# A change to a kernel

A Trainium2 kernel in Tile. Each change is traced through the code before it is run; then its result is given, and at the end why.

## The inputs

From the reference program:

~~~python
D_MODEL = 1024
BATCH = 1
SEQ = 256
DEPTH = 2
GRID_W = 64
CTX_LEN = 256
EPS = 1e-6
ROPE_BASE = 10000.0
ATTN_BLOCK = 128
A_HEADS = 4
A_DK = 128
A_DV = 128
A_WIDTH = A_HEADS * A_DK
HGRN_CHUNK = 16
B_HEADS = 4
B_HALF = 64
B_DV = 2 * B_HALF
B_WIDTH = B_HEADS * B_DV
EVEN_IN = 5 * A_WIDTH + 3 * B_WIDTH
C_HEADS = 16
C_KV_HEADS = 4
C_HEAD_DIM = 64
C_WINDOW = 128
ODD_IN = (C_HEADS + 2 * C_KV_HEADS) * C_HEAD_DIM
N_EXPERTS = 16
N_GROUPS = 4
EXPERTS_PER_GROUP = N_EXPERTS // N_GROUPS
TOP_K = 2
D_EXPERT = 1024
MOE_BLOCK = 128
N_EVEN = (DEPTH + 1) // 2
N_ODD = DEPTH // 2
F32 = jnp.float32
DEPTH_2 = 1
D_MIX = D_MODEL
ATTN_HEADS = 4
QK_NOPE_DIM = 128
QK_ROPE_DIM = 64
QK_HEAD_DIM = QK_NOPE_DIM + QK_ROPE_DIM
V_HEAD_DIM = 128
ATTN_WIDTH = ATTN_HEADS * V_HEAD_DIM
Q_LORA_RANK = 256
KV_LORA_RANK = 128
ROPE_THETA = 10000.0
Q_BLOCK = 128
LRU_WIDTH = D_MIX - ATTN_WIDTH
LRU_HEADS = 4
LRU_BLOCK = LRU_WIDTH // LRU_HEADS
CONV_WIDTH = 4
LRU_C = 8.0
D_FF_EXPERT = 256
def setup_inputs(seed=0):
    out = dict(first_inputs(seed))
    for name, value in second_inputs(seed + 1).items():
        if name != "x":
            out[name + "_2"] = value
    return out
def setup_inputs(seed=0):
    import zlib
    import numpy as np
    out = dict(_drawn_inputs(seed))
    spreads = {}
    factors = {'norm_mix_g': 2.769,
     'hgrn_lb_logits': 8.0,
     'hgrn_onorm_g': 4.229,
     'diff_subln_g': 3.317,
     'swa_sink': 64.0,
     'norm1_g_2': 3.122,
     'q_a_norm_2': 7.214,
     'kv_a_norm_2': 3.458,
     'q_norm_2': 8.0,
     'k_norm_2': 8.0,
     'lru_ba_2': 27.114,
     'lru_bx_2': 8.0,
     'attn_out_norm_2': 14.962,
     'lru_out_norm_2': 15.319,
     'b_router_group_2': 18.319,
     'b_router_expert_2': 27.913,
     'conv_b_2': 2.985,
     'norm2_g_2': 5.454}
    for name, (base, spread) in spreads.items():
        noise = np.random.default_rng([zlib.crc32(name.encode()), seed]).standard_normal(out[name].shape)
        drawn = base * np.exp(spread * noise) if base else spread * noise
        out[name] = __import__('jax').numpy.asarray(drawn.astype(out[name].dtype))
    for name, factor in factors.items():
        out[name] = (out[name] * factor).astype(out[name].dtype)
    return out
~~~

## The kernel

This version passes the check below. Parts that the changes do not touch are left out, as marked.

~~~python
import itertools
from contextlib import ExitStack
import numpy as np
import concourse.bass as bass
from concourse import mybir
from concourse.ap import AP
F32 = mybir.dt.float32
F32R = mybir.dt.float32r
BF16 = mybir.dt.bfloat16
I32 = mybir.dt.int32
U8 = mybir.dt.uint8
AF = mybir.ActivationFunctionType
ALU = mybir.AluOpType
AX = mybir.AxisListType
PSUM = bass.MemoryType.PSUM
DRAM = bass.MemoryType.DRAM
P = 128
D = 1024
KT = 8
# ... lines 20 to 30 left out
NVEC = 119, 176
NVR = 3
C_ID, C_TRI, C_SEL, C_GW, C_EW, C_TOK, C_E0 = 0, 128, 256, 258, 262, 294, 296
C_RK, C_LOW4, C_LOW8, C_ROW = 328, 344, 360, 424
NCST = 440
D_IOTA, D_SWA, D_CAUS, D_INV = 0, 512, 1024, 1152
D_HM, D_ROPE = 1184, 2208
NCS2 = 2848
PLAN = (96, 64, 96, 32) + (96, 64, 96, 64) + (96, 96, 64, 96) + (96, 64, 96, 64)
PLAN2 = (64,) * 12 + (32,) * 20
FIXED2 = 6
AHEAD = 4
# ... lines 43 to 48 stand in the diff
    p = np.arange(P)
    c[:, C_ID:C_ID + P] = np.eye(P)
    r = D_ROPE
    for m in range(P):
        b, q = divmod(m, 32)
        if q < 16:
            e[b * 32 + q + 16, r + m] = -1.0
        else:
            e[b * 32 + q - 16, r + m] = 1.0
    t = np.arange(256)
    half = 32
    inv = (1.0 / (np.float32(10000.0) ** (np.arange(0, half, 2, dtype=np.float32) / np.float32(half)))).astype(np.float32)
# ... lines 61 to 84 left out
    for rank, i in enumerate(place):
# ... lines 86 to 113 left out
class Columns:
    def __init__(self, x):
        self.t = [t.rearrange("p a d -> p (a d)").rearrange("p (k n) -> p k n", k=KT // 2) for t in x.t]
        self.shape = [P, KT, 512]
# ... lines 118 to 123 left out
class K:
    caps = (PLAN, 64, PLAN2)
    def __init__(self, tc, ins, out):
        self.tc, self.nc, self.I, self.out = tc, tc.nc, ins, out
        self.n = 0
        self.ac = {}
        self.nw2, self.nw4 = 10, 7
# ... lines 131 to 133 left out
    def t(self, pool, shape, tag, dt=F32, **kw):
        self.n += 1
        return pool.tile(list(shape), dt, name=f"{tag}_{self.n}", tag=tag, **kw)
    def pool(self, st, **kw):
        return st.enter_context(self.tc.tile_pool(**kw))
    def w2(self, pool, shape, dt=F32):
        return self.t(self.B or pool, shape, "w2", dt, bufs=self.nw2)
    def w4(self, pool, shape, dt=F32):
        return self.t(pool, shape, "w4", dt, bufs=self.nw4)
    def page(self, src, q=None):
        n = src.shape[2]
        m = 8 if n <= 256 else 4
        ws = []
        for i in range(0, KT, m):
            w = self.t(self.pg, [P, m, n], "pg")
            (q or self.nc.sync).dma_start(out=w, in_=src[:, i:i + m, :])
            ws.append(w)
        return Halves(ws)
    def setup(self, ctx, pages):
        tc, nc, I = self.tc, self.nc, self.I
        self.const = self.pool(ctx, name="const", bufs=1)
        self.pg = self.pool(ctx, name="pg", bufs=pages)
# ... lines 156 to 160 left out
        self.late = self.pool(ctx, name="late", bufs=1, reuse_waits="tile")
        self.xs = Tokens([self.const.tile([P, 2, D], F32, name="xs"), self.t(self.late, [P, 2, D], "pg")])
# ... lines 163 to 169 left out
    def vectors(self, ps, vr):
        nc = self.nc
        nc.scalar.dma_start(out=vr, in_=self.I["vecs"].rearrange("(a p) n -> p a n", a=NVR))
        tp = self.t(ps, [P, NVR, P], "tp")
# ... lines 174 to 179 left out
        self.st = self.const.tile([P, 2, KT, 32], F32, name="st")
        nc.vector.memset(self.st, 0.0)
        for i, (s, j) in enumerate(((0, 0), (0, 1), (1, 0))):
            nc.vector.tensor_tensor(out=self.st[:, s, :, j], in0=self.vc[:, i * 8:(i + 1) * 8],
                                    in1=sg[:, i * 8:(i + 1) * 8], op=ALU.mult)
    def ada_chunk(self, ps, which, j, parts):
        nc, I = self.nc, self.I
        w = I["ada_w"][which] if which < 2 else I["w_ada_2"]
        s = 0 if which < 2 else 1
        wt = self.page(w[j])
        pa = self.t(ps, [P, 512], "ad", bufs=1) if which == 2 and j >= 4 else self.t(ps, [P, 512], "mm")
        for kk in range(2):
            for g in range(4):
                k = g + 4 * kk
                nc.tensor.matmul(out=pa[32 * g:32 * g + 32, :], lhsT=self.st[:, s, k, :],
                                 rhs=wt[:, k, :], start=(kk == 0), stop=(kk == 1))
# ... lines 196 to 221 left out
    def as_row(self, ps, tag, which, v, who, row):
        nc = self.nc
        for half in range(2):
            pr = self.t(ps, [P, 512], tag)
# ... lines 226 to 243 left out
    def h_transposed(self, ps, pool, hT, tiles, acol, bcol, src=None):
# ... lines 245 to 275 left out
    def split(self, pool, w, tag, bufs, copy=None):
        nc = self.nc
        tags = [tag] * 2 if isinstance(tag, str) else tag
        bufs = [bufs] * 2 if isinstance(bufs, int) else bufs
# ... lines 280 to 331 left out
        tp = self.t(ps, [P, 4, P], "tp")
# ... lines 333 to 340 left out
    def hgrn_head(self, ps, A, hT, w, h, vt, yT):
# ... lines 342 to 366 left out
        nc.scalar.copy(out=Pm, in_=pd)
# ... lines 368 to 386 left out
        pg = self.proj_feat(ps, hT, w, 3 * P, 0, 512)
# ... lines 388 to 409 left out
        po = self.t(ps, [P, 4, P], "o", bufs=2)
# ... lines 411 to 421 left out
    def rope_t(self, ps, A, src, out):
        nc = self.nc
        pr = self.t(ps, [P, 256], "lv")
# ... lines 425 to 429 left out
    def diff_lambda(self):
# ... lines 431 to 433 left out
        pr = self.t(sm, [P, 2, 64], "dlp", bufs=1)
# ... lines 435 to 443 left out
    def diff_head(self, ps, A, hT, w, c0, h, vt, yT):
# ... lines 445 to 456 left out
        po = self.t(ps, [P, 4, P], "o", bufs=2)
        for ti in range(4):
            k0, nk = (0, 512) if ti < 2 else (256, 256)
            nt = nk // P
            pr, rc = [], []
            for m in range(2):
                sc = self.t(ps, [P, nk], "lv")
# ... lines 464 to 489 left out
    def out_proj(self, ps, A, yT, w, tiles, rows, layer, tmp=None, x0=None):
# ... lines 491 to 505 left out
    def end_B(self, st, n, name, h=True):
# ... lines 507 to 513 left out
        return self.pool(st, name=f"Y{name}", bufs=1, side="right", reuse_waits="tile")
# ... lines 515 to 522 left out
        nc, I = self.nc, self.I
# ... lines 524 to 554 left out
    def router(self, ps, A, layer, t):
        nc = self.nc
        x, w = self.xs[:, t, :], t // 2
        xT = self.w4(A, [P, KT, P])
        junk = self.w4(A, [P, D])
        ss = self.t(self.sm, [P, 1], "ss")
        nc.scalar.activation(out=junk, in_=x, func=AF.Square, accum_out=ss)
        nc.vector.tensor_scalar(out=ss, in0=ss, scalar1=1.0 / D, scalar2=EPS, op0=ALU.mult, op1=ALU.add)
        r = self.t(self.sm, [P, 1], f"rr{t}", bufs=1)
        nc.gpsimd.tensor_tensor(out=r, in0=ss, in1=self.nh[:, 0:1], op=ALU.pow)
        if self.h:
            hi, lo = (y[:, t, :] for y in self.h)
            nc.scalar.activation(out=hi, in_=x, func=AF.Copy, scale=r)
            nc.vector.scalar_tensor_tensor(out=lo, in0=x, scalar=r, in1=hi.bitcast(F32), op0=ALU.mult, op1=ALU.subtract)
        self.rr.append(r)
        for k4 in range(2):
# ... lines 571 to 574 left out
            (nc.vector.tensor_copy if k4 else nc.scalar.copy)(out=xT[:, k4 * 4:k4 * 4 + 4, :], in_=tp)
        nl = self.rb.shape[2]
        pl = self.t(ps, [P, nl], "lv")
# ... lines 578 to 580 left out
    def mixer0(self):
        tc, nc, I = self.tc, self.nc, self.I
        with ExitStack() as st:
            A = self.pool(st, name="A", bufs=2, reuse_waits="tile")
            parts = self.pool(st, name="parts", bufs=3, reuse_waits="tile")
            ps = self.pool(st, name="psA", bufs=2, space=PSUM, reuse_waits="tile")
            self.vectors(ps, self.w2(A, [P, NVR, P]))
            x0 = []
            for i in range(4):
                x = self.w4(A, [P, D])
# ... lines 591 to 598 left out
            def weights(src):
                return self.split(A, self.page(src), "wh", 3)
            vt, dv = (self.t(A, [P, 4, 512], n, bufs=1) for n in ("vt", "dv"))
            w = weights(I["w0a"][0])
            self.hm = self.t(A, [P, 8, P], "hm", U8, bufs=1)
            hm = self.w4(A, [P, 1024])
# ... lines 605 to 608 left out
            for t in range(4):
                nc.scalar.copy(out=vt[:, t, :], in_=self.proj_tok(ps, hT, t, w, 0, 512))
            yT = Columns(self.xs)
            hg, df = {}, {}
            def dval(_=0):
                w = weights(I["w0a"][1])
                for t in range(4):
                    nc.scalar.copy(out=dv[:, t, :], in_=self.proj_tok(ps, hT, t, w, 0, 512))
            def H(h):
                if h not in hg:
                    hg[h] = self.hgrn_head(ps, A, hT, weights(I["w0b"][h]), h, vt, yT)
                next(hg[h])
            def F(h):
                if h not in df:
                    df[h] = self.diff_head(ps, A, hT, weights(I["w0c"][h]), 0, h, dv, yT)
# ... lines 624 to 632 left out
            g1 = [self.as_row(ps, "lv", 0, 2, who, self.w4(A, [P, D])) for who in range(2)]
            x0 = []
            for i in range(4):
                x = self.w4(A, [P, D])
# ... lines 637 to 643 left out
    def mixer1(self):
        tc, nc, I = self.tc, self.nc, self.I
        with ExitStack() as st:
            self.nw4 = 5
            A = self.pool(st, name="A1", bufs=2, reuse_waits="tile")
            parts = self.pool(st, name="parts1", bufs=3, reuse_waits="tile")
            ps = self.pool(st, name="psA1", bufs=2, space=PSUM, reuse_waits="tile")
# ... lines 651 to 664 left out
            for b in range(2):
                pm = self.proj_feat(ps, hT, w, b * P, 0, 512)
                raw = self.w2(A, [P, 256])
                nc.scalar.copy(out=raw, in_=pm[:, 0:256])
                t = self.t(B, [P, 512], "kT")
                nc.scalar.copy(out=t[:, 256:512], in_=pm[:, 256:512])
# ... lines 671 to 673 left out
            for t in range(4):
                nc.scalar.copy(out=v[:, t, :], in_=self.proj_tok(ps, hT, t, w, 256, 256))
            yT = self.t(A, [P, KT, 256], "yT1", bufs=1)
            todo = [(w_, (v_, h_)) for w_, v_ in ((1, 4), (1, 3), (1, 5), (2, 1), (2, 0)) for h_ in range(2)]
            for b in range(8):
# ... lines 679 to 682 left out
                nc.scalar.copy(out=raw, in_=pm)
# ... lines 684 to 686 left out
                for _ in range((1, 1, 1, 1, 1, 1, 1, 1)[b]):
                    w_, v_ = todo.pop(0)
                    self.ada(ps, parts, w_, (v_,))
            for w_, v_ in todo:
                self.ada(ps, parts, w_, (v_,))
            Y = self.end_B(st, PA1, "1")
            self.ffn_gain(1)
            self.router_start(ps, A, 1)
            g1 = [self.as_row(ps, "lv", 1, 2, 0, self.w4(A, [P, D]))]
            wo = []
            for half in range(2):
                w = self.page(I["w1o"][half])
                wo.append(self.split(A, w, "wh", 4))
            self.out_proj(ps, A, self.split_y(Y, yT, ("y0", "y1")), wo, range(2), g1, 1, lambda: self.t(parts, [P, 512], "part"))
    def swa_block(self, ps, A, q, k, v, b, sink, nsink, swa, yT):
        nc = self.nc
        heads = [(b // 4) * 8 + (b % 4) + 4 * m for m in range(2)]
# ... lines 704 to 714 stand in the diff
                nc.vector.reduce_max(out=mx, in_=sc, axis=AX.X)
                self.ts(nb[:, m, t:t + 1], mx, -0.125, ALU.mult, nsink[:, h:h + 1], ALU.min)
                p_ = self.w2(A, [P, 512])
                nc.scalar.activation(out=p_, in_=sc, func=AF.Exp, scale=0.125, bias=nb[:, m, t:t + 1], accum_out=sm[:, m, t:t + 1])
                pr.append(p_)
        es = self.t(self.sm, [P, 2, 2], "es4")
        for m in range(2):
            nc.scalar.activation(out=es[:, m, :], in_=nb[:, m, :], func=AF.Exp, bias=sink[:, heads[m]:heads[m] + 1])
# ... lines 723 to 733 stand in the diff
                    nc.scalar.activation(out=x, in_=x, func=AF.Copy, scale=sm[:, m, t:t + 1])
# ... lines 735 to 743 stand in the diff
        nc, I, A = self.nc, self.I, self.sm
        pi_ = self.t(A, [P, 2], "pos_i", I32, bufs=1)
        nc.sync.dma_start(out=pi_, in_=I["positions_2"].rearrange("o (t p) -> p (o t)", p=P), allow_slow_non_contiguous=True)
        pf = self.t(A, [P, 2], "pos_f", bufs=1)
        nc.vector.tensor_copy(pf, pi_)
        inv = tmp[:, 0:32]
        nc.sync.dma_start(out=inv, in_=I["cst2"][:, D_INV:D_INV + 32])
        ang, k = (tmp[:, i:i + 64].rearrange("p (t n) -> p t n", t=2) for i in (32, 96))
        self.tt(ang, inv.unsqueeze(1).to_broadcast([P, 2, 32]), pf.unsqueeze(2).to_broadcast([P, 2, 32]), ALU.mult)
        magic = 12582912.0
        def parts_of(m):
            c, rest = [], m
            for _ in range(2):
                f, e = np.frexp(rest)
                hi = float(np.ldexp(np.round(f * 4096.0), int(e) - 12))
                c.append(hi)
                rest -= hi
            return c + [float(np.float32(rest))]
        def less(x, m, shift):
            self.ts(k, x, float(1.0 / m), ALU.mult, shift, ALU.add)
# ... lines 764 to 770 left out
        for i, (shift, add) in enumerate(((0.25, np.pi / 2), (0.0, 0.0))):
# ... lines 772 to 774 left out
            if add:
                self.ts(x, x, float(add), ALU.add)
# ... lines 777 to 793 left out
    def rope_tok(self, A, x, c, s, out):
        n = x.shape[1]
# ... lines 796 to 803 left out
    def mixer2(self):
        tc, nc, I = self.tc, self.nc, self.I
        self.nw2, self.nw4 = 5, 3
        with ExitStack() as st:
            A = self.pool(st, name="A2", bufs=2, reuse_waits="tile")
            ps = self.pool(st, name="psA2", bufs=2, space=PSUM, reuse_waits="tile")
            B = self.begin_B("B2")
            row = self.t(self.pg, [P, D], "pg")
# ... lines 812 to 814 left out
            wkvb = self.t(B, [P, D], "wkvb", bufs=1)
            nc.sync.dma_start(out=row, in_=I["final_norm_g"].unsqueeze(0).broadcast_to([P, D]))
# ... lines 817 to 822 left out
            posb = self.t(B, [P, 256], "posb", I32, bufs=1)
# ... lines 824 to 829 left out
            xg = self.t(A, [P, 2, D], "mT", bufs=1)
            junk = self.t(A, [P, 2, D], "qkT", bufs=1)
            xn, rs = [], []
            for t in range(2):
                x = self.xs[:, t, :]
# ... lines 835 to 837 left out
                for i, src in enumerate((x, g)):
                    nc.scalar.activation(out=junk[:, t, :], in_=src, func=AF.Square, accum_out=ss[:, i:i + 1])
                ms = self.t(self.sm, [P, 2], "ms2f", bufs=2)
                self.ts(ms, ss, 1.0 / D, ALU.mult)
# ... lines 842 to 845 left out
                n = self.w4(A, [P, D])
# ... lines 847 to 850 left out
            for t in range(2):
                nc.scalar.activation(out=self.xs[:, t, :], in_=xg[:, t, :], func=AF.Copy, scale=rs[t][:, 0:1])
# ... lines 853 to 855 left out
            for t in range(2):
                nc.scalar.copy(out=lat[:, t, :], in_=self.proj_tok(ps, hT, t, w0, 0, 448))
# ... lines 858 to 865 left out
            todo = iter(ada[0:3] + [lru, None, None, *ada[3:4], lru, None, *ada[4:5], lru, *ada[5:], wo, wo])
            def fill(n=1):
                for f in itertools.islice(todo, n):
# ... lines 869 to 872 left out
            Y = self.end_B(st, PA2, "2", h=False)
            self.ffn_gain(2)
            self.router_start(ps, A, 2)
            g1 = [self.as_row(ps, "lv", 2, 2, 0, self.w4(A, [P, D]))]
            self.out_proj(ps, A, self.split_y(A, mT, ("qkT", "aux")), wos, range(2), g1, 2, lambda: self.t(Y, [P, 512], "t", bufs=2))
    def mla(self, ps, A, B, lat, wqb, wkvb, qn, kn, caus, mT, fill):
# ... lines 879 to 881 left out
        for t in range(2):
            for (c0, n, v) in ((0, 256, V_QA), (256, P, V_KVA)):
                x = lat[:, t, c0:c0 + n]
# ... lines 885 to 887 left out
                for b in range(n // P):
                    tp = self.t(ps, [P, P], "tp")
                    nc.tensor.transpose(tp, xn[:, b * P:(b + 1) * P], self.idn)
                    nc.scalar.activation(out=qaT[:, c0 // P + b, t * P:(t + 1) * P], in_=tp, func=AF.Copy,
                                         scale=self.vc[:, v + b:v + b + 1])
# ... lines 893 to 906 left out
        for t in range(2):
            ts_ = slice(t * P, (t + 1) * P)
            for w in range(2):
# ... lines 910 to 912 left out
                src, pes = [], None
# ... lines 914 to 957 left out
        scale = 192.0 ** -0.5
        for t in range(2):
# ... lines 960 to 963 left out
            po = self.t(ps, [P, 4, P], "o", bufs=1)
            s_ = self.t(self.sm, [P, 4], "s4", bufs=2)
            for h0 in range(2):
                sc = self.t(ps, [P, nh, nk], "lv")
# ... lines 968 to 986 left out
                pT = self.w2(A, [P, nh, t + 1, P])
# ... lines 988 to 1012 left out
    def lru(self, ps, A, B, hT, gl, wg, posb, mT):
# ... lines 1014 to 1026 left out
        for b0 in (0, 2):
# ... lines 1028 to 1061 left out
        for b0, xc, r, a2 in gates:
            nc.scalar.activation(out=a2, in_=a2, func=AF.Sqrt, scale=-1.0, bias=1.0)
        for b0, xc, r, a2 in gates:
# ... lines 1065 to 1080 left out
        pr = self.t(ps, [P, 2, P], "lv")
# ... lines 1082 to 1088 left out
    def tt(self, out, a, b, op):
        self.nc.vector.tensor_tensor(out=out, in0=a, in1=b, op=op)
    def ts(self, out, a, s1, op0, s2=None, op1=None):
        if s2 is None:
            self.nc.vector.tensor_scalar(out=out, in0=a, scalar1=s1, scalar2=None, op0=op0)
        else:
            self.nc.vector.tensor_scalar(out=out, in0=a, scalar1=s1, scalar2=s2, op0=op0, op1=op1)
    def first_max(self, R, c, weights, tag):
        nt, n = c.shape[1], c.shape[2]
# ... lines 1098 to 1119 left out
        nt, m = goh.shape[1], E // ng
# ... lines 1121 to 1127 left out
    def route_sigmoid(self, R, L, nt, normed):
# ... lines 1129 to 1135 left out
        pr = self.t(R, [P, nt * 4, 6], "prs")
# ... lines 1137 to 1142 left out
        goh, _ = self.first_max(R, gs, self.cst[:, C_GW:C_GW + 4], "goh")
        rk = self.ranks(R, sg, 4)
        oh = self.chosen(R, rk, goh, E, 4)
        def weights():
            wt = self.t(R, [P, 2, nt], "wt")
            tmp = self.t(R, [P, 2, nt, E], "tmp")
            self.tt(tmp, oh, aff.unsqueeze(1).to_broadcast([P, 2, nt, E]), ALU.mult)
            nc.vector.reduce_sum(out=wt, in_=tmp, axis=AX.X)
            s = self.t(R, [P, nt], "ws")
            self.tt(s, wt[:, 0, :], wt[:, 1, :], ALU.add)
            nc.vector.reciprocal(out=s, in_=s)
            self.tt(wt, wt, s.unsqueeze(1).to_broadcast([P, 2, nt]), ALU.mult)
            return wt
        return oh, weights
    def route_softmax(self, R, L, nt, normed):
# ... lines 1158 to 1164 left out
        def weights():
            gl = self.t(R, [P, nt, 4], "gl")
            self.tt(gl, L[:, :, 0:4], mg.unsqueeze(2).to_broadcast([P, nt, 4]), ALU.subtract)
            nc.scalar.activation(out=gl, in_=gl, func=AF.Exp)
            gp = self.t(R, [P, nt], "gp")
            nc.vector.reduce_sum(out=gp, in_=gl, axis=AX.X)
            tmp = self.t(R, [P, 2, nt, E], "tmp")
            self.tt(tmp, oh, el.unsqueeze(1).to_broadcast([P, 2, nt, E]), ALU.mult)
            m = self.t(R, [P, 2, nt], "em")
            nc.vector.reduce_sum(out=m, in_=tmp, axis=AX.X)
            e = self.t(R, [P, nt], "ee")
            self.tt(e, m[:, 1, :], m[:, 0, :], ALU.subtract)
            nc.scalar.activation(out=e, in_=e, func=AF.Exp)
            s = self.t(R, [P, nt], "ws")
            nc.vector.scalar_tensor_tensor(out=s, in0=e, scalar=1.0, in1=gp, op0=ALU.add, op1=ALU.mult)
            wt = self.t(R, [P, 2, nt], "wt")
            nc.vector.reciprocal(out=wt[:, 0, :], in_=s)
            self.tt(wt[:, 1, :], wt[:, 0, :], e, ALU.mult)
            return wt
# ... lines 1184 to 1187 left out
    def slots(self, ps, R, oh, nt, E, plan):
        nc = self.nc
        M = self.t(R, [P, nt, E], "M", BF16)
        self.tt(M, oh[:, 0], oh[:, 1], ALU.add)
        pr = self.t(ps, [P, nt + 1, E], "x")
# ... lines 1193 to 1202 left out
        base, cap = self.t(R, [P, E], "base"), self.t(R, [P, E], "cap")
# ... lines 1204 to 1249 left out
    def pick(self, R, oh, g, tag):
        _, _, nt, E = oh.shape
# ... lines 1252 to 1260 left out
        at = self.t(R, [E, E], "at")
# ... lines 1262 to 1270 left out
    def beyond(self, R, oh, info, nt, E, plan, ob):
        nc = self.nc
        rank, base, cap, _ = info
# ... lines 1274 to 1299 left out
    def gather(self, s, G, sl, base, n, xT):
        nc, nt, ps = self.nc, s.nt, s.ps
        a = self.ac[s.layer]
        oh = []
        for t in range(nt):
# ... lines 1305 to 1308 left out
            else:
                self.tt(b, sl[:, :, t], base.to_broadcast([P, 2]), ALU.subtract)
            m = self.t(G, [P, n], "oha")
# ... lines 1312 to 1314 left out
        if nt == 4:
# ... lines 1316 to 1318 left out
            kind = self.t(G, [P, n], "kind")
            nc.scalar.copy(out=kind, in_=pc)
        yield
        for k in range(KT):
            px = self.t(ps, [P, nt // 2, n], "x")
            for w in range(nt // 2):
                ops = [(x[:, t, k * P:(k + 1) * P], oh[t]) for t in (2 * w, 2 * w + 1) for x in s.h]
                for i, (l_, r_) in enumerate(ops):
                    nc.tensor.matmul(out=px[:, w, :], lhsT=l_, rhs=r_, start=(i == 0), stop=(i == len(ops) - 1))
            o = xT[:, k, 0:n]
            if nt == 4 or k % 2:
                nc.scalar.activation(out=o, in_=px[:, 0, :], func=AF.Identity, scale=a[:, 4, k, 0:1], bias=a[:, 3, k, 0:1])
# ... lines 1331 to 1336 left out
            yield
    def block(self, s, base):
        nc, M = self.nc, s.M
        sid = self.t(self.sm, [P, 1], "sid")
        if isinstance(base, int):
            self.ts(sid, self.cst[:, C_TOK:C_TOK + 1], float(base), ALU.add)
        else:
            self.tt(sid, self.cst[:, C_TOK:C_TOK + 1], base, ALU.add)
        n = s.nt * P
        a = self.t(M, [P, n], "sa", bufs=1)
        self.ts(a, s.rows[0], sid, ALU.is_equal)
        S = self.t(M, [P, n], "S", F32R)
        nc.vector.scalar_tensor_tensor(out=S, in0=s.rows[1], scalar=sid, in1=a, op0=ALU.is_equal, op1=ALU.add)
        w = self.t(self.sm, [P, 2], "sw")
        for j in range(2):
            a = self.t(M, [P, n], "sa", bufs=1)
# ... lines 1353 to 1356 left out
        hi, lo = (self.t(M, [P, D], "w4", F32R, bufs=s.nw4) for _ in range(2))
        if base == 0 and s.pad:
            for y in (hi, lo):
                nc.scalar.activation(out=y[0:s.pad, :], in_=self.cst[0:s.pad, 0:1].to_broadcast([s.pad, D]), func=AF.Copy, scale=0.0)
        return S, wc, hi, lo
    def put(self, s, src, s0, c0):
        nc = self.nc
        n, w = src.shape
        d = 0
        while d < n:
            b, o = divmod(s0 + d, P)
            m = min(n - d, 32 if o % 64 else P - o)
            if b not in s.blk:
                s.blk[b] = self.block(s, s.base if s.base is not None else b * P)
            S, wc, hi, lo = s.blk[b]
            x, h = src[d:d + m, :], hi[o:o + m, c0:c0 + w]
            nc.scalar.activation(out=h, in_=x, func=AF.Copy, scale=wc[o:o + m, :])
            nc.vector.scalar_tensor_tensor(out=lo[o:o + m, c0:c0 + w], in0=x, scalar=wc[o:o + m, :], in1=h.bitcast(F32),
                                           op0=ALU.mult, op1=ALU.subtract)
            d += m
    def scatter(self, s, blocks, n=P, last=False):
        nc = self.nc
        parts = []
        for i, b in enumerate(blocks):
# ... lines 1381 to 1383 left out
        for t in range(s.nt):
            for h in range(2):
                cols = slice(h * 512, (h + 1) * 512)
                px = self.t(s.ps, [P, 512], "x")
                for i, (S, y, m) in enumerate(parts):
                    nc.tensor.matmul(out=px, lhsT=S[0:m, t * P:(t + 1) * P], rhs=y[0:m, cols], start=(i == 0), stop=(i == len(parts) - 1))
                x = self.t(s.M, [P, 512], "t")
                self.tt(x, px, s.g2[t // 2][:, cols], ALU.mult)
                o = self.xs[:, t, cols]
                (nc.vector if last and h else nc.gpsimd).tensor_tensor(out=o, in0=o, in1=x, op=ALU.add)
                yield
    def expert_wide(self, s, src, x64, x32, s0):
        nc, ps, M = self.nc, s.ps, s.M
        pg, pu = (self.t(ps, [P, 512], f"gu{i}", bufs=1) for i in range(2)) if x64 else (None, None)
        pq = self.t(ps, [P, 512], "gu2", bufs=1) if x32 else None
        m64 = 32 if x32 else 64
        for k2 in range(0, KT, 2):
            if s.base is None:
                ws = [self.wpage([P, 2, D]) for _ in range(2)]
                for i, w in enumerate(ws):
                    nc.sync.dma_start(out=w, in_=src[0][k2 // 2, i])
                rows = [[w[:, kk, :] for w in ws] for kk in range(2)]
            s.need(min(k2 + AHEAD, KT))
            for kk in range(2):
                k = k2 + kk
                if s.base is None:
                    wk = rows[kk]
                else:
                    w = self.wpage([P, 2, D])
                    for i in range(2):
                        nc.sync.dma_start(out=w[:, i, :], in_=src[0][k // 2, i, :, k % 2, :])
                    wk = [w[:, i, :] for i in range(2)]
                f = dict(start=(k == 0), stop=(k == KT - 1))
                for w, o in zip(wk, (pg, pu)) if x64 else ():
                    for q in range(0, P, m64):
                        g, r = divmod(q, 64)
                        nc.tensor.matmul(out=o[q:q + m64, :], lhsT=x64[0][:, k, x64[1] + r:x64[1] + r + m64],
                                         rhs=w[:, 512 * g:512 * g + 512], **f)
                if x32:
                    for q in range(4):
                        nc.tensor.matmul(out=pq[32 * q:32 * q + 32, :], lhsT=x32[0][:, k, x32[1]:x32[1] + 32],
                                         rhs=wk[q // 2][:, 512 * (q % 2):512 * (q % 2) + 512], **f)
            s.work()
        def hidden(n, gate, up, tag):
            hd = self.t(M, [P, 512], "hid", bufs=1)
# ... lines 1429 to 1434 left out
            ht = self.t(M, [P, 4, n], f"hT{n}", bufs=1)
# ... lines 1436 to 1438 left out
        h64 = hidden(P, pg, pu, "tp") if x64 else None
        h32 = hidden(64, pq[0:64, :], pq[64:P, :], "py2") if x32 else None
        py = self.t(ps, [P, 512], "py", bufs=1) if x64 else None
        p2 = self.t(ps, [P, 256], "py2", bufs=1) if x32 else None
        for k2 in range(0, KT, 2):
            w = self.wpage([P, 2, D])
            nc.sync.dma_start(out=w, in_=src[1][k2 // 2])
            for kk in range(2):
                g, b = divmod(k2 + kk, 4)
                f = dict(start=(k2 + kk == 0), stop=(k2 + kk == KT - 1))
                for q in range(0, P, m64) if x64 else ():
                    h, r = divmod(q, 64)
                    nc.tensor.matmul(out=py[q:q + m64, :], lhsT=h64[:, b, 64 * g + r:64 * g + r + m64],
                                     rhs=w[:, kk, 512 * h:512 * h + 512], **f)
                if x32:
                    for q in range(4):
                        nc.tensor.matmul(out=p2[32 * q:32 * q + 32, :], lhsT=h32[:, b, 32 * g:32 * g + 32],
# ... lines 1456 to 1466 stand in the diff
        r = min(P // ne, 64)
        n = r * ne
        pg = self.t(ps, [P, 512], "gu0", bufs=2)
        s.need(KT)
        for i in range(2):
            ws = []
            for src in srcs:
                w = self.wpage([P, KT, 256])
                nc.sync.dma_start(out=w, in_=src[0][i])
                ws.append(w)
            for k in range(KT):
                for e in range(ne):
                    nc.tensor.matmul(out=pg[r * e:r * e + r, 256 * i:256 * i + 256], lhsT=xT[:, k, c0 + r * e:c0 + r * e + r],
# ... lines 1480 to 1482 left out
        hd = self.t(M, [P, 256], "hid")
        nc.scalar.activation(out=hd[0:n], in_=pg[0:n, 0:256], func=AF.Silu)
        self.tt(hd[0:n], hd[0:n], pg[0:n, 256:512], ALU.mult)
        yield
        tp = self.t(ps, [P, 2, n], "tp", bufs=1)
        for b in range(2):
            nc.tensor.transpose(tp[:, b, :], hd[0:n, b * P:(b + 1) * P], self.idn[0:n, 0:n])
        ht = self.t(M, [P, 2, n], "hT64", bufs=1)
# ... lines 1491 to 1493 left out
        py = [self.t(ps, [P, 512], f"py{h}", bufs=1) for h in range(2)]
        wd = []
        for src in srcs:
            w = self.wpage([P, 2, D])
            nc.sync.dma_start(out=w, in_=src[1])
            wd.append(w)
        for h in range(2):
            for b in range(2):
                for e in range(ne):
                    nc.tensor.matmul(out=py[h][r * e:r * e + r, :], lhsT=ht[:, b, r * e:r * e + r],
                                     rhs=wd[e][:, b, 512 * h:512 * h + 512], start=(b == 0), stop=(b == 1))
            self.put(s, py[h][0:n, :], s0, 512 * h)
    def wpage(self, shape):
        self.wn += 1
        p = self.pools[self.wn % len(self.pools)]
        return self.t(p, shape, "pg")
    def moe(self, layer, plan, npages):
        tc, nc, I = self.tc, self.nc, self.I
        nt = 4 if layer == 0 else 2
        E = 32 if layer == 2 else 16
        ob = 64
        plan = plan if isinstance(plan, tuple) else (plan,) * E
        nw = nt // 2
        with ExitStack() as st:
            M = self.pool(st, name=f"M{layer}", bufs=2, reuse_waits="tile")
            G = self.pool(st, name=f"G{layer}", bufs=1, reuse_waits="tile")
            P2 = self.pool(st, name=f"P{layer}", bufs=npages, reuse_waits="tile") if npages else None
            ps = self.pool(st, name=f"psM{layer}", bufs=2, space=PSUM, reuse_waits="tile")
            self.own = self.ahead + [P2] * npages
            self.pools = self.ahead + [self.late] * (layer > 0) + [self.pg] * self.npg + [P2] * npages
            if self.ahead:
                st.enter_context(self.stB)
                self.ahead = []
# ... lines 1527 to 1532 stand in the diff
                p += units[-1][1]
            step = (3, 4, 2)[layer]
            cuts = [0, *range(1 if layer == 0 else step, len(units), step), len(units)]
            rounds = [units[a:b] for a, b in zip(cuts, cuts[1:])]
            bases = [s.pad + sum(plan[:p]) for p in range(E + 1)]
            spans = [(bases[r[0][0]], bases[sum(r[-1])]) for r in rounds]
            nx = max(b - a for a, b in spans)
            self.iota = self.t(G, [P, nx], "iota")
            e0 = self.cst[:, C_E0:C_E0 + 32]
            if layer == 2:
                self.ones32 = self.t(G, [P, E], "ones32")
# ... lines 1544 to 1547 left out
            L = self.L
            def normed():
                s.h, self.h = self.h, None
                missing = () if s.h else range(nt)
                s.h = s.h or tuple(self.t(M, [P, nt, D], f"h{i}", F32R, bufs=1) for i in range(2))
                for t in missing:
                    x = self.t(M, [P, D], "w4", bufs=s.nw4)
                    nc.scalar.activation(out=x, in_=self.xs[:, t, :], func=AF.Copy, scale=self.rr[t])
                    nc.scalar.copy(out=s.h[0][:, t, :], in_=x)
                    nc.gpsimd.tensor_tensor(out=s.h[1][:, t, :], in0=x, in1=s.h[0][:, t, :].bitcast(F32), op=ALU.subtract)
            oh, weights = (self.route_sigmoid if layer < 2 else self.route_softmax)(G, L, nt, normed)
            sl, info = self.slots(ps, G, oh, nt, E, plan)
            s.g2 = [self.as_row(ps, "x", layer, 5, w, self.t(M, [P, D], "w4", bufs=s.nw4)) for w in range(nw)]
            s.ei = self.places(s, G, info[3], E) if info[3] is not None else None
            s.rows = self.slot_rows(s, (sl[:, 0, :], sl[:, 1, :]), ("tp", "py0") if layer == 2 else None)
            if nt == 4:
                s.ones = self.t(G, [P, P], "ones", F32R)
                nc.vector.tensor_copy(s.ones, self.ones_b)
                s.ds = self.t(G, [P, KT], "ds")
                self.tt(s.ds, self.ac[0][:, 3, :, 1], self.ac[0][:, 3, :, 0], ALU.subtract)
            srcs = [I[n][layer] for n in ("moe_gu", "moe_d")] if layer < 2 else [I[n] for n in ("moe2_gu", "moe2_d")]
            def matrices(p):
                if info[3] is None or p < (FIXED2 if layer == 2 else 1):
# ... lines 1571 to 1573 left out
                return self.of_expert(srcs, e)
            xts = []
            def xtile():
                return self.t(M, [P, KT, nx], "xT")
            def fill(span):
                b0, b1 = span
                xts.append(xtile())
                return self.gather(s, G, sl, b0, min(max(b1 - b0, 192), nx), xts[-1])
            def need(k):
                while s.got < k:
                    next(s.todo[0])
# ... lines 1585 to 1591 stand in the diff
            late = []
            s.todo = [None, None]
            def work():
                for g in s.todo:
                    if g:
                        next(g, None)
            def finish(i):
                if s.todo[i]:
                    for _ in s.todo[i]:
                        pass
                s.todo[i] = None
# ... lines 1603 to 1608 stand in the diff
                    s.todo[1] = self.scatter(s, b, n - b[-1] * P if last else P, last)
                    done = (b[-1] + 1) * P
            s.todo[0] = itertools.chain(*[fill(x) for x in spans[:2]])
            for i, r in enumerate(rounds):
                if i:
                    finish(0)
                    if i + 1 < len(rounds):
                        s.todo[0] = fill(spans[i + 1])
                for p, ne in r:
                    b0 = bases[p]
                    xT, c0 = xts[i], b0 - spans[i][0]
                    if layer == 2:
                        late.append((self.expert_narrow(s, [matrices(q) for q in range(p, p + ne)], xT, c0, b0), p + ne))
                        next(late[-1][0])
                    else:
                        n64 = plan[p] // 64 * 64
                        self.expert_wide(s, matrices(p), (xT, c0) if n64 else None, (xT, c0 + n64) if plan[p] % 64 else None, b0)
                        late.append(((), p + 1))
                    while len(late) > (layer == 2 and p + ne < E):
                        g, e = late.pop(0)
                        for _ in g:
                            pass
                        scatter_to(bases[e], e == E)
                    if layer == 1 and p == 1:
                        self.early2(self.t(M, [P, 512], "t"))
            finish(1)
            slo, end, nbl = self.beyond(G, oh, info, nt, E, plan, ob)
            self.overflow(s, G, slo, end, nbl, E, ob, srcs, xtile)
    def slot_rows(self, s, cols, tags=None):
        out = []
        for i, src in enumerate(cols):
            pr = self.t(s.ps, [P, s.nt, P], tags[i], bufs=1) if tags else self.t(s.ps, [P, s.nt, P], "x")
            for t in range(s.nt):
                self.nc.tensor.matmul(out=pr[:, t, :], lhsT=src[:, t:t + 1].to_broadcast([P, P]), rhs=self.idn, start=True, stop=True)
            r = self.t(s.M, [P, s.nt * P], f"row{self.nrow % 4}", bufs=1)
            self.nrow += 1
            self.nc.scalar.copy(out=r, in_=pr.rearrange("p t n -> p (t n)"))
# ... lines 1646 to 1648 left out
    def of_expert(srcs, e):
        one = {6: "o a m p k n -> (o a) m p k n", 5: "o a p k n -> (o a) p k n", 4: "o p k n -> (o p) k n"}
        return [s_[bass.ds(e, 1)].rearrange(one[len(s_.shape)]) for s_ in srcs]
    def overflow(self, s, G, slo, end, nbl, E, ob, srcs, xtile):
# ... lines 1653 to 1655 left out
        it = self.t(G, [P, 1], "it")
        nc.vector.memset(it, 0.0)
        self.pools = self.own
        with tc.If(n > 0):
            s.rows = self.slot_rows(s, (slo[:, 0, :], slo[:, 1, :])) + s.rows[2:]
            with tc.For_i(0, n, 1) as i:
                ge = self.t(G, [P, E], "ge")
                self.tt(ge, end, it.to_broadcast([P, E]), ALU.is_le)
                ef = self.t(G, [P, 1], "ef")
                nc.vector.reduce_sum(out=ef, in_=ge, axis=AX.X)
                ei = self.t(G, [P, 1], "ei", I32)
# ... lines 1667 to 1669 left out
                s.base = self.t(G, [P, 1], "obase")
                self.ts(s.base, it, float(ob), ALU.mult)
                xT = xtile()
                for _ in self.gather(s, G, slo, s.base, ob, xT):
                    pass
                s.got = KT
                src = self.of_expert(srcs, e)
                if s.layer < 2:
                    self.expert_wide(s, src, (xT, 0), None, 0)
                else:
                    for _ in self.expert_narrow(s, [src], xT, 0, 0):
                        pass
                for _ in self.scatter(s, [0], ob):
                    pass
                self.ts(it, it, 1.0, ALU.add)
def body(tc, ins, out):
    with ExitStack() as ctx:
# ... lines 1687 to 1694 left out
        for t in range(2):
            tc.nc.sync.dma_start(out=out.rearrange("o (t p) d -> p (o t) d", p=P)[:, t, :], in_=k.xs[:, t, :])
def prepare(inputs):
# ... lines 1698 to 1714 left out
    def cols(x, n):
        x = x.reshape(*x.shape[:-2], KT, P, x.shape[-1] // n, n)
        return np.ascontiguousarray(np.moveaxis(x, (-2, -3, -4), (-4, -3, -2)))
    def pairs(x):
        x = x.reshape(*x.shape[:-2], x.shape[-2] // (2 * P), 2, P, x.shape[-1])
# ... lines 1720 to 1725 left out
    d["moe2_d"] = np.ascontiguousarray(a["w_down_2"][0].reshape(32, 2, P, D).transpose(0, 2, 1, 3))
# ... lines 1727 to 1731 left out
    w = np.concatenate([w[:, :D][:, perm], w[:, D:]], 1).reshape(KT, P, 3, 512)
# ... lines 1733 to 1743 left out
def kernel(**inputs):
# ... lines 1745 to 1749 left out
    ins = {n: nc.dram_tensor(f"in_{n}_dram", a.shape, mybir.dt.from_np(a.dtype), kind="ExternalInput").ap()
           for n, a in arrays.items()}
    out = nc.dram_tensor("out_0_dram", (1, 256, D), F32, kind="ExternalOutput").ap()
# ... lines 1753 to 1756 left out
~~~

## The check

Each version is built for the chip and then run in the instruction-level simulator with its race detector on. The run must end, and the outputs must be finite and agree with the reference within bounds. A version can fail by a data race, a semaphore race, a deadlock, NaN or inf, wrong values, a read of memory that it has not written, or a refusal by the build. The simulator fills memory that was never written with NaN and refuses most reads of bytes that still belong to an earlier tile. Tile gives a tile its slot at its first write; tiles of one tag take their slots in the order in which the code first writes them, while other ready work may be reordered; a deadlock over slots is found when the kernel is built. The race detector takes semaphore waits and drains, with what follows from them, as order. Queue order serves between TensorE's matmuls and transposes, except in the row-tile case below; on another engine it does not order a compute instruction's write after an earlier compute instruction's read, whatever the distance. It also counts as data races, when nothing orders them, two engines on one PSUM bank and 32-partition quadrant, reads included; two matmuls from different row tiles of one tiling mode into one bank and quadrant; and two Pool instructions in which different Q7 cores both read or both write the same 16 partitions, the cores being counted from each operand's start partition. A wait on an engine's compute instruction covers its earlier compute instructions. Most reads of SBUF or PSUM bytes last written under another tensor's name are refused, padding included.

## Change 1, to the kernel above

~~~diff
--- before.py
+++ after.py
@@ -43,6 +43,7 @@
 PA1 = 4
 PA2 = 7
 FAR = 65536.0
+FAR0 = 1024
 def _consts():
     c = np.zeros((P, NCST), np.float32)
     e = np.zeros((P, NCS2), np.float32)
@@ -704,11 +705,12 @@
         nb = self.t(self.sm, [P, 2, 2], "nb4")
         sm = self.t(self.sm, [P, 2, 2], "sm4")
         pr = []
-        for m in range(2):
-            h = heads[m]
-            for t in range(2):
-                sc = self.t(ps, [P, 512], "lv")
+        for t in range(2):
+            scs = [self.t(ps, [P, 512], "lv") for _ in range(2)]
+            for m, sc in enumerate(scs):
                 nc.tensor.matmul(out=sc, lhsT=q[64 * m:64 * m + 64, t * P:(t + 1) * P], rhs=k[64 * m:64 * m + 64, :], start=True, stop=True)
+            for m, sc in enumerate(scs):
+                h = heads[m]
                 c = (1 - t) * P
                 self.tt(sc[:, c:c + P], sc[:, c:c + P], swa[:, t * P:t * P + P], ALU.add)
                 mx = self.t(self.sm, [P, 1], "mx")
@@ -723,11 +725,10 @@
         self.tt(sm, sm, es, ALU.add)
         nc.vector.reciprocal(out=sm, in_=sm)
         po = self.t(ps, [P, 256], "o", bufs=1)
-        for m in range(2):
-            kh = (b // 4) * 2 + m
-            pT = self.w4(A, [P, 4, 256])
-            for t in range(2):
-                x = pr[2 * m + t]
+        pT = [self.w4(A, [P, 4, 256]) for _ in range(2)]
+        for t in range(2):
+            for m in range(2):
+                x = pr[2 * t + m]
                 if t:
                     self.ts(x, x, sm[:, m, t:t + 1], ALU.mult)
                 else:
@@ -735,9 +736,11 @@
                 tp = self.t(ps, [P, 4, P], "tp")
                 for j in range(4):
                     nc.tensor.transpose(tp[:, j, :], x[:, j * P:(j + 1) * P], self.idn)
-                (nc.vector.tensor_copy if t else nc.scalar.copy)(out=pT[:, :, t * P:(t + 1) * P], in_=tp)
-            for j in range(4):
-                nc.tensor.matmul(out=po[64 * m:64 * m + 64, :], lhsT=v[:, j, 64 * kh:64 * kh + 64], rhs=pT[:, j, :],
+                (nc.vector.tensor_copy if t else nc.scalar.copy)(out=pT[m][:, :, t * P:(t + 1) * P], in_=tp)
+        for j in range(4):
+            for m in range(2):
+                kh = (b // 4) * 2 + m
+                nc.tensor.matmul(out=po[64 * m:64 * m + 64, :], lhsT=v[:, j, 64 * kh:64 * kh + 64], rhs=pT[m][:, j, :],
                                  start=(j == 0), stop=(j == 3))
         nc.vector.tensor_copy(yT[:, b, :], po)
     def early2(self, tmp):
@@ -1456,11 +1459,42 @@
                                          rhs=w[:, kk, 256 * q:256 * q + 256], **f)
             s.work()
         s.ready()
-        for h in range(2) if x64 else ():
-            self.put(s, py[64 * h:64 * h + 64, :], s0, 512 * h)
-        if x32:
-            for q in range(4):
-                self.put(s, p2[32 * q:32 * q + 32, :], s0 + (64 if x64 else 0), 256 * q)
+        st = None
+        for src, r, b0, c0 in ((py, 64, s0, 0), (p2, 32, s0 + (64 if x64 else 0), 512)):
+            if src is None:
+                continue
+            n = src.shape[1]
+            if s.base is None and b0 < s.far:
+                st = st if st is not None else self.t(M, [P, D], "w4", bufs=s.nw4)
+                nc.scalar.copy(out=st[:, c0:c0 + n], in_=src)
+                for q in range(P // r):
+                    nc.scalar.dma_start(out=s.y[b0:b0 + r, n * q:n * q + n], in_=st[r * q:r * q + r, c0:c0 + n])
+            else:
+                for q in range(P // r):
+                    self.put(s, src[r * q:r * q + r, :], b0, n * q)
+    def combine(self, s, G, sl):
+        nc, nt = self.nc, s.nt
+        c, f = self.t(G, [P, 2, nt], "cbc"), self.t(G, [P, 2, nt], "cbf")
+        i = self.t(G, [P, 2, nt], "cbi", I32)
+        self.ts(c, sl, s.far - 1.0, ALU.min)
+        nc.vector.tensor_copy(i, c)
+        self.ts(f, sl, float(s.far), ALU.is_lt)
+        self.tt(f, f, s.wt, ALU.mult)
+        ys = [self.t(s.M, [P, nt, D], f"h{j}", bufs=1) for j in range(2)]
+        for t in range(nt):
+            for j in range(2):
+                nc.gpsimd.indirect_dma_start(out=ys[j][:, t, :], out_offset=None, in_=s.y,
+                                             in_offset=bass.IndirectOffsetOnAxis(ap=i[:, j, t:t + 1], axis=0))
+        yield
+        for t in range(nt):
+            a, b = (y[:, t, :] for y in ys)
+            nc.scalar.activation(out=a, in_=a, func=AF.Copy, scale=f[:, 0, t:t + 1])
+            nc.vector.scalar_tensor_tensor(out=a, in0=b, scalar=f[:, 1, t:t + 1], in1=a, op0=ALU.mult, op1=ALU.add)
+            yield
+            self.tt(a, a, s.g2[t // 2], ALU.mult)
+            o = self.xs[:, t, :]
+            nc.gpsimd.tensor_tensor(out=o, in0=o, in1=a, op=ALU.add)
+            yield
     def expert_narrow(self, s, srcs, xT, c0, s0):
         nc, ps, M = self.nc, s.ps, s.M
         ne = len(srcs)
@@ -1527,6 +1561,9 @@
             s = type("S", (), {})()
             s.M, s.ps, s.nt, s.layer, s.blk, s.base, s.nw4 = M, ps, nt, layer, {}, None, (6, 3, 3)[layer]
             s.pad = self.pad(plan)
+            s.far = FAR0 if layer == 0 else 0
+            if s.far:
+                s.y = self.pool(st, name="Y", bufs=1, space=DRAM).tile([s.far, D], F32, name="y")
             units, p = [], 0
             while p < E:
                 units.append((p, P // plan[p] if layer == 2 else 1))
@@ -1585,7 +1622,7 @@
             def ready():
                 if len(s.rows) > 2:
                     return
-                wt = weights()
+                wt = s.wt = weights()
                 s.rows += self.slot_rows(s, (wt[:, 0, :], wt[:, 1, :]))
             s.ready = ready
             done = 0
@@ -1603,6 +1640,11 @@
             s.work, s.need, s.got = work, need, 0
             def scatter_to(n, last=False):
                 nonlocal done
+                if done < s.far:
+                    if n < s.far:
+                        return
+                    s.todo[1] = self.combine(s, G, sl)
+                    done = s.far
                 b = range(done // P, -(-n // P) if last else n // P)
                 if b:
                     finish(1)
~~~

### Trace

1. The diff, in order.
   - `FAR0 = 1024` is new.
   - `swa_block`, scores: `t` becomes the outer loop. Two `lv` PSUM tiles are live together, and `pr` is indexed `2 * t + m`.
   - `swa_block`, output: two `w4` tiles `pT` live at once. The two 64-partition halves of `po` are interleaved over `j`.
   - `expert_wide`, tail: for `b0 < s.far`, `py`/`p2` are copied to `st` (tag `w4`) and sent by DMA to the DRAM tile `s.y`. Otherwise `put` runs as before.
   - `combine` is new: index tiles in G, `ys` in M under tags `h0`/`h1` with bufs=1, indirect gathers, a weighted sum, and an add into `self.xs`.
   - `moe`: `s.far`, `s.y` and `s.wt`; `scatter_to` starts `combine`.

2. `swa_block`, scores. `pr` is filled for (t,m) = (0,0),(0,1),(1,0),(1,1) and read as `pr[2 * t + m]`, so 0, 1, 2, 3 match. The two matmuls use rows 0-63 and 64-127, which are different row tiles. Could they share a bank? Each writes its own [P,512] F32 tile, 2 KiB, a whole bank, and `lv` has 2 buffers. Trip t=1 takes its slots when the Exp reads of t=0 end; those reads need nothing from t=1. This closes.

3. `swa_block`, output. `pT` holds two of the 5 `w4` slots set by `self.nw4 = 5`. Four `p_` tiles occupy four of the 10 `w2` slots. Each `pT[m]` is written in both column halves, t=0 and t=1, before the j loop reads it. Are the two accumulation groups open at once in one bank a fault? `po[0:64]` covers quadrants 0-1 and `po[64:128]` quadrants 2-3. The Trainium skill's page on PSUM states that `first_mm` clears bits only on the quadrants written, and that groups in different quadrants are independent. Both matmuls contract over 128 rows, so they differ in column tile only. This closes.

4. Rows of `s.y`. Layer 0 prefix sums of PLAN are 0, 96, 160, 256, 288, 384, 448, 544, 608, 704, 800, 864, 960, 1056, 1120, 1216, 1280. `pad` is left out; 0 is taken here.
   - First trip p=0: `py` goes to rows 0-63 in two 512-column parts, `p2` to rows 64-95 in four 256-column parts.
   - Middle trip p=3 (32): `py` is None and `p2` goes to rows 256-287.
   - p=12: `py` has b0=960 and fills 960-1023; `p2` has b0=1024 and goes to `put`.

   Rows 0-1023 are all written. `st` columns 0:512 and 512:768 are written before their DMAs read them. In layers 1 and 2 `s.far` is 0, so `b0 < s.far` is false and `s.y` is not evaluated.

5. `scatter_to`. n=96 up to 960 returns with `done` = 0. At p=12, n=1056: `combine` is made, `done` = 1024, and `range(8, 8)` is empty. n=1120 is empty too. n=1216 gives block 8, and `finish(1)` exhausts `combine` first. n=1280 gives block 9. No block is missed or repeated.

6. `combine`, values. `c` is at most 1023, so an index for an overflowed token stays inside `s.y`, and `f` is 0 there since `is_lt` fails. `s.wt` is set by `ready`, called in every `expert_wide`, well before p=13. Reading the whole of `s.y` depends on all its writes through the DRAM tile. On values this closes.

7. Slots of `ys`. `ys = [self.t(s.M, [P, nt, D], f"h{j}", bufs=1) ...]`. Does another tile own tags `h0`/`h1` of M in layer 0? `normed` has `s.h = s.h or tuple(self.t(M, [P, nt, D], f"h{i}", F32R, bufs=1) ...)`, used when `self.h` is empty. The printed `end_B` calls are in `mixer1` and `mixer2` only. `mixer0` prints no `begin_B`, and `if self.ahead:` in `moe` shows that some layer has no pages from `end_B`. The end of `mixer0` is left out, yet what is printed fits `self.h` empty for layer 0. Then `s.h` holds the single slots of `h0` and `h1`, each 4·1024·4 = 16 KiB.

8. When is `s.h` released? Once `normed` has made it, its readers are the matmuls of `gather`, `for x in s.h`. With cuts [0,1,4,7,10,13,16] the last normal gather is for round 5, exhausted by `finish(0)` at i=5. `combine` first runs in `work()` of p=13, after that. So the round gathers do not block it.

9. Are there later readers? After the rounds, `self.overflow(...)` is traced for every layer, and within `tc.For_i` it runs `for _ in self.gather(s, G, slo, s.base, ob, xT)`. That reads `s.h` again. `combine` does not rebind `s.h`, and no printed line rebuilds it. A release depends on all accessors of its tile, so the old `h0`/`h1` tiles stay held until the overflow loop is past, whether or not the loop runs at run time.

10. Could the scheduler put overflow first? The overflow block ends in `self.scatter(s, [0], ob)`, whose `o = self.xs[:, t, cols]` is read and written. `combine` reads and writes the same `self.xs[:, t, :]` earlier in the code, so overflow waits for it. `combine` waits for `ys`, `ys` waits for the slots of `s.h`, and `s.h` waits for the gather inside the overflow block, which is scheduled as one unit. That is a closed cycle, whatever the routing.

11. The other tags. `w4` in M has 6 slots: in the rounds, two for `s.g2`, the others for `st` and for the hi/lo pairs of blocks 8 and 9. 2+2+2 = 6 fits, and each `st` is freed after its DMAs, so no second cycle appears. `cbc`, `cbf` and `cbi` are 32 bytes each. If `self.h` did exist in layer 0, `h0`/`h1` would instead be 32 KiB of new space, a total that cannot be formed from the printed lines.

12. Weighing. The attention reorder, the DRAM rows and the block ranges hold. The slot cycle on `h0`/`h1` is independent of schedule and data and would be met while the kernel is built, before any simulated value. Its one premise is that `s.h` of layer 0 lies in M, which the printed lines support without showing the end of `mixer0`. The forecast is a deadlock over slots.

Verdict before the run: it deadlocks (chance of passing: 13 in 100).

### Result

The version deadlocked.

~~~text
DeadlockException: Deadlock detected!
Tile pg_1886_9555 (needed by I-9556, InstDMACopy from kernel.py::1448) is waiting for a slot of tag 'pg' of pool 'late' (bufs=1); all of that tag's slots are held by pg_1_70.
Tile h0_1233_6621 (needed by I-6625, InstDMACopy from kernel.py::1486) is waiting for a slot of tag 'h0' of pool 'M0' (bufs=1); all of that tag's slots are held by h0_739_3415.
Tile h1_1234_6622 (needed by I-6628, InstDMACopy from kernel.py::1486) is waiting for a slot of tag 'h1' of pool 'M0' (bufs=1); all of that tag's slots are held by h1_740_3416.
Tile t_1294_7041 (needed by I-7042, InstTensorTensor from kernel.py::1093) is waiting for a slot of tag 't' of pool 'M0' (bufs=2); all of that tag's slots are held by t_1286_7005, t_1290_7023.
Tile x_1300_7065 (needed by I-7066, InstMatmult from kernel.py::1392) is waiting for a slot of tag 'x' of pool 'psM0' (bufs=2); all of that tag's slots are held by x_1293_7038, x_1297_7056.
If the tiles on a line above must be live at the same time, raise bufs= for their tag or give some of them another tag.
  line 1795, in kernel: with _tile.TileContext(nc) as tc:
~~~

## Trying a fix

Steps 7 to 10 found this: h0_1233 and h1_1234 are the ys of combine, and their single M0 slots are held by h0_739 and h1_740, likely s.h, which overflow reads. The late pg, t and x lines likely wait behind combine's update of xs.

~~~diff
--- before.py
+++ after.py
@@ -1481,12 +1481,11 @@
         self.ts(f, sl, float(s.far), ALU.is_lt)
         self.tt(f, f, s.wt, ALU.mult)
-        ys = [self.t(s.M, [P, nt, D], f"h{j}", bufs=1) for j in range(2)]
         for t in range(nt):
+            y = self.t(s.M, [P, 2, D], "xT")
             for j in range(2):
-                nc.gpsimd.indirect_dma_start(out=ys[j][:, t, :], out_offset=None, in_=s.y,
+                nc.gpsimd.indirect_dma_start(out=y[:, j, :], out_offset=None, in_=s.y,
                                              in_offset=bass.IndirectOffsetOnAxis(ap=i[:, j, t:t + 1], axis=0))
-        yield
-        for t in range(nt):
-            a, b = (y[:, t, :] for y in ys)
+            yield
+            a, b = y[:, 0, :], y[:, 1, :]
             nc.scalar.activation(out=a, in_=a, func=AF.Copy, scale=f[:, 0, t:t + 1])
             nc.vector.scalar_tensor_tensor(out=a, in0=b, scalar=f[:, 1, t:t + 1], in1=a, op0=ALU.mult, op1=ALU.add)
~~~

Each token tile now takes 2*1024 floats under xT, the size of [P, 8, 256], so M gains no space. When combine first runs in p=13, the last round's xT is already written and holds one slot; round 4's slot is free after p=12 and serves the four tiles in turn. Their releases need nothing from overflow. Values, the left-out pad and the DRAM gather, never reached by a simulated run, remain the main risk. Chance of passing: 77 in 100.

The patched version passed the check.

The pass confirms that the `xT` slots break the cycle, and that values and DRAM gathers satisfy the check; the patched version was not run on a chip. The patch cures the fault and keeps the whole change. One thing differs: in code order all eight gathers stood before the first weighted sum, and now each token tile's pair of gathers stands just before that tile's sum and takes one `xT` slot. The left-out `pad` stays unseen.

## Why change 1 failed

The deciding rule is Tile's own: a tile frees its slot only after all its accessors, and a reader traced later counts, even inside the `tc.If` of `overflow`. Before the change no printed line after `s.h` asked for tags `h0` and `h1` in this pool, so holding those slots to the end of the layer blocked nothing; the results of every block went through `put` and `scatter`.

On a chip. The build stops while the instructions are being ordered, so no program exists and nothing reaches a chip.

The trace in hindsight. The forecast was right, by the real cause. Steps 7, 9 and 10 decided it.

The recounted sums hold: bases 960, 1056, 1216 and 1280, empty block range at 1056, blocks 8 and 9 afterwards, 16 KiB per `h` tile.

Step 7 rested on the left-out end of `mixer0`; the message bears it out, since the holders' tags sit in pool 'M0'. Step 4 took `pad` as 0 without its lines. Step 6 took the DRAM dependency of `s.y` on trust; the patched version keeps that path and passes.

To carry over. When a change asks for a tag whose slots may all be held, find the last traced accessor of each tile that holds one, conditional blocks included, and check whether it must wait for the new tile or for work that depends on it. If that is so for every holder, the build deadlocks.
